# A change to a kernel

A Trainium2 kernel in raw Bass. Each change is traced through the code before it is run; then its result is given, and at the end why.

## The inputs

From the reference program:

~~~python
D_MODEL = 1024
BATCH = 1
SEQ = 512
DEPTH = 1
GRID_W = 64
HEAD_DIM = 64
NA_HEADS = 8
NA_WIN_H = 8
NA_WIN_W = 16
GQA_HEADS = 8
GQA_KV_HEADS = 2
Q_BLOCK = 128
ROPE_THETA = 10000.0
PEER_HEADS = 8
PEER_NKEYS = 128
PEER_EXPERTS = PEER_NKEYS * PEER_NKEYS
PEER_QDIM = 256
PEER_HALF = PEER_QDIM // 2
PEER_TOPK = 16
PEER_CHUNK = 128
EPS = 1e-6
NA_WIDTH = NA_HEADS * HEAD_DIM
GQA_Q_WIDTH = GQA_HEADS * HEAD_DIM
GQA_KV_WIDTH = GQA_KV_HEADS * HEAD_DIM
IN_SPLITS = (NA_WIDTH, NA_WIDTH, NA_WIDTH, GQA_Q_WIDTH, GQA_KV_WIDTH, GQA_KV_WIDTH, D_MODEL, D_MODEL)
IN_WIDTH = sum(IN_SPLITS)
IN_SPLIT_POINTS = tuple(int(p) for p in np.cumsum(IN_SPLITS)[:-1])
PLE_DIM = 256
D_MIX_SSD = D_MODEL
D_MIX_CONV = D_MODEL
D_MIX = D_MIX_SSD + D_MIX_CONV
SSD_HEAD_DIM = 64
SSD_HEADS = D_MIX_SSD // SSD_HEAD_DIM
SSD_GROUPS = 2
HEADS_PER_GROUP = SSD_HEADS // SSD_GROUPS
D_STATE = 64
SSD_CONV_W = 4
CHUNK = 128
SSD_CONV_DIM = D_MIX_SSD + 2 * SSD_GROUPS * D_STATE
SC_CONV_W = 3
def setup_inputs(seed=0):
    out = dict(first_inputs(seed))
    for name, value in second_inputs(seed + 1).items():
        if name != "x":
            out[name + "_2"] = value
    return out
def setup_inputs(seed=0):
    import zlib
    import numpy as np
    out = dict(_drawn_inputs(seed))
    spreads = {}
    factors = {'gqa_q_norm_g': 3.447, 'gqa_k_norm_g': 3.252, 'ssd_conv_b_2': 3.496, 'd_skip_2': 2.843}
    for name, (base, spread) in spreads.items():
        noise = np.random.default_rng([zlib.crc32(name.encode()), seed]).standard_normal(out[name].shape)
        drawn = base * np.exp(spread * noise) if base else spread * noise
        out[name] = jnp.asarray(drawn.astype(out[name].dtype))
    for name, factor in factors.items():
        out[name] = (out[name] * factor).astype(out[name].dtype)
    return out
~~~

## The kernel

This version passes the check below. Parts that the changes do not touch are left out, as marked.

~~~python
from contextlib import ExitStack
import numpy as np
import concourse.bass as bass
from concourse import mybir
F32 = mybir.dt.float32
F32R = mybir.dt.float32r
U32 = mybir.dt.uint32
BF16 = mybir.dt.bfloat16
ALU = mybir.AluOpType
ACT = mybir.ActivationFunctionType
AX = mybir.AxisListType.X
P = 128
SEQ = 512
TT = SEQ // P
D = 1024
KT = D // P
EPS = 1e-6
GRID_W = 64
DH = 64
HEADS = 8
WIN_H, WIN_W = 8, 16
ATT_W = HEADS * DH
KV_HEADS = 2
KEYS = 2 * P
KEY0 = (0, P // 2, P + P // 2, SEQ - KEYS)
ROPE_THETA = 10000.0
PK = 128
# ... lines 28 to 30 left out
SLOTS = PH * TOPK
GT = TT - 1
DT = TT - 1
DN = DT * P
RG = 5
PAIRS = 5 * TOPK
SCATTERED = 1
# ... lines 38 to 43 left out
Q_TOK = 32
Q_BLK = P // Q_TOK
# ... lines 46 to 58 left out
WBLK = 4096
RING = 3
B_QB, B_KVB, B_VA, B_KA, B_QA = range(5)
# ... lines 62 to 77 left out
PARTS = 4
PART = WBLK // PARTS
# ... lines 80 to 89 left out
LOW = HEADS // 2 * SEQ
# ... lines 91 to 97 left out
R_GQK = 0
R_DTB = R_GQK + ATT_W + KV_HEADS * DH
# ... lines 100 to 102 left out
def bc(ap, n):
    return ap.unsqueeze(len(ap.shape)).broadcast_to(list(ap.shape) + [n])
def by_col(ap):
    return ap.rearrange("p (r c) -> p c r", c=GRID_W)
def col_rows(ap):
    return ap.rearrange("p (c r) -> p c r", r=SEQ // GRID_W)
def mid(ap, n):
    return ap.unsqueeze(1).broadcast_to([ap.shape[0], n, ap.shape[1]])
class Core:
    def __init__(self, nc, ctx, t):
        self.nc, self.t = nc, t
        sb = lambda name, shape, dt=F32: ctx.enter_context(nc.sbuf_tensor(name, shape, dt))
        self.X = sb("x_res", [P, TT, D])
        self.XT = sb("XT", [P, KT, SEQ])
        self.tab = sb("tab_sb", [P, NTAB])
        self.cols = sb("cols_sb", [P, NCOL])
        self.rows = sb("rows_sb", [P, NROW])
        self.ss = sb("ss", [P, TT])
        self.ms = sb("ms", [P, TT])
        self.rn = sb("rn", [P, TT])
        self.ss2 = sb("ss2", [P, TT])
        self.ms2 = sb("ms2", [P, TT])
        self.rr = sb("rr", [P, TT])
        self.xn = self.XT[:].rearrange("p a b -> p (a b)").rearrange("p (t d) -> p t d", t=TT)
        self.half = sb("half", [P, 48])
        self.bank = [ctx.enter_context(nc.psum_tensor(f"bank{i}", [P, 512], F32)) for i in range(8)]
        self.w_loaded = [ctx.enter_context(nc.semaphore(f"w_loaded{i}")) for i in range(RING)]
        self.ur = sb("ur", [P, 2, KT * P])
        self.ar = sb("ar", [P, 2, SEQ])
# ... lines 132 to 135 left out
        self.steps = 0
        self.xhi, self.xlo, self.whi, self.wlo, self.stored = signals(nc, ctx, "x_hi x_lo w_hi w_lo o_stored")
        self.ident = self.tab[:, T_ID:T_ID + P]
        self.tri = self.tab[:, T_TRI:T_TRI + P]
        self.iota = self.tab[:, T_IOTA:T_IOTA + P]
# ... lines 141 to 146 stand in the diff
        x = self.kq[:, at:at + n]
# ... lines 148 to 153 stand in the diff
        sp.dma_start(self.W[:, b % RING, :], self.t["w_stream"][b]).then_inc(self.w_loaded[b % RING], 16)
    def link(self, dve, ins):
        self.steps += 1
        ins.then_inc(self.step, 1)
        dve.wait_ge(self.step, self.steps)
    def wait_w(self, pe, b):
        pe.wait_ge(self.w_loaded[b % RING], 16 * (b // RING + 1))
# ... lines 161 to 168 left out
def norm_sums(act, c, src, junk, made=None, at=0):
    for tt in range(TT):
        if made is not None:
            act.wait_ge(made, at + tt + 1)
        act.activation(junk[:, tt], src[:, tt], ACT.Square, accum_out=c.ss[:, tt:tt + 1]).then_inc(c.squared, 1)
def norm_rsqrt(pool, c, n):
# ... lines 175 to 177 left out
    pool.tensor_tensor(c.rn[:], c.ms[:], c.half[:, 0:TT], ALU.pow).then_inc(c.rooted, 1)
S_PROJECT, S_TURNED, S_MERGED, S_EXPERTS, S_PRE, S_CONV, S_SCAN, S_POST = (KT * i for i in range(8))
IN_PIECE = 512
IN_PIECES = [(b, part) for b in range(5) for part in range(4 if b == B_KVB else 8)]
# ... lines 182 to 192 left out
def transposes_pe(pe, c, src, n, order=range(TT)):
    for i, tt in enumerate(order):
# ... lines 195 to 201 left out
        for tt in range(TT):
            mm = pe.transpose(c.bank[kt % 4][:, tt * P:(tt + 1) * P], src[:, tt, kt * P:(kt + 1) * P], c.ident)
        mm.then_inc(c.turned, 1)
def halves_act(act, c, col, n, Xh, kts=range(KT)):
    for kt in kts:
        act.wait_ge(c.turned, n * KT + kt + 1)
        gain = 1.0 if col is None else c.cols[:, col + kt:col + kt + 1]
        act.activation(Xh[:, kt], c.bank[kt % 4][:], ACT.Copy, scale=gain).then_inc(c.xhi, 1)
def halves_dve(dve, c, col, n, Xh, Xl, kts=range(KT)):
    for kt in kts:
        dve.wait_ge(c.xhi, HALVES[n] + kt + 1)
        if col is None:
            dve.tensor_tensor(Xl[:, kt], c.bank[kt % 4][:], Xh[:, kt].bitcast(F32), ALU.subtract).then_inc(c.xlo, 1)
        else:
            dve.scalar_tensor_tensor(out=Xl[:, kt], in0=c.bank[kt % 4][:], scalar=c.cols[:, col + kt:col + kt + 1],
                                     in1=Xh[:, kt].bitcast(F32), op0=ALU.mult, op1=ALU.subtract).then_inc(c.xlo, 1)
def phase_project(c, a):
    nc, t = c.nc, c.t
    with ExitStack() as ctx:
        HN = a.y
        Xh, Xl = c.Xh, c.Xl
        Wh = [ctx.enter_context(nc.sbuf_tensor(f"Ih{i}", [P, IN_PIECE], F32R)) for i in range(3)]
        Wl = [ctx.enter_context(nc.sbuf_tensor(f"Il{i}", [P, IN_PIECE], F32R)) for i in range(3)]
        hs = ctx.enter_context(nc.sbuf_tensor("hs", [P, 3, 40], F32))
# ... lines 226 to 235 stand in the diff
        N = len(IN_PIECES)
        TURN = IN_PIECES.index((B_QA, 1))
        ends = {i: b for i, (b, part) in enumerate(IN_PIECES) if i + 1 == N or IN_PIECES[i + 1][0] != b}
        def piece(i):
            b, part = IN_PIECES[i]
            return c.W[:, b % RING, part * IN_PIECE:(part + 1) * IN_PIECE]
        def bank(g):
            return c.bank[4 * (1 - g // 4 % 2) + g % 4]
        def project_out(g, copy, sem):
            src = bank(g)
            i = g % 4
            if g < 4:
                copy(QK[:, i, 0:ATT_W], src[:], 1.0).then_inc(sem, 1)
# ... lines 249 to 261 stand in the diff
                sp.dma_start(c.X[:, tt], t["x"][tt * P:(tt + 1) * P, :]).then_inc(c.row_in[tt], 16)
            for to, name in ((c.tab, "tab"), (c.cols, "cols"), (c.rows, "rows")):
                sp.dma_start(to[:], t[name]).then_inc(c.const_in, 16)
            for b in range(RING):
# ... lines 266 to 272 stand in the diff
            sp.wait_ge(va_kept, 16)
        @block.scalar
        def _(act):
            copy = lambda o, i, s: act.activation(o, i, ACT.Copy, scale=s)
            def hi(i):
                c.wait_w(act, IN_PIECES[i][0])
                if i - 3 in ends:
                    act.wait_ge(grp, 4 * (ends[i - 3] + 1))
                elif i >= 3:
# ... lines 282 to 294 stand in the diff
            act.wait_ge(c.const_in, CONST_FIRST)
            halves_act(act, c, C_G1, T_FIRST, Xh, range(4))
            hi(0)
            halves_act(act, c, C_G1, T_FIRST, Xh, range(4, KT))
            hi(1)
            hi(2)
            for i in range(3, N):
# ... lines 302 to 326 stand in the diff
                dve.wait_ge(c.whi, i + 1)
                dve.tensor_tensor(Wl[i % 3][:], piece(i), Wh[i % 3][:].bitcast(F32), ALU.subtract).then_inc(c.wlo, 1)
# ... lines 329 to 336 stand in the diff
                dve.wait_ge(c.row_in[tt], 16)
                dve.tensor_tensor_reduce(HN[:, tt], c.X[:, tt], c.X[:, tt], 1.0, 0.0, ALU.mult, ALU.add, c.ss[:, tt:tt + 1]).then_inc(c.squared, 1)
            dve.wait_ge(c.rooted, N_FIRST + 1)
            for tt in range(TT):
# ... lines 341 to 350 left out
            out(B_QB)
# ... lines 352 to 355 left out
            dve.wait_ge(grp_a, SHARED // 2)
            dve.wait_ge(grp_d, SHARED // 2)
# ... lines 358 to 362 left out
            dve.tensor_reduce(rooted(hs[:, 0]), heads(S1), AX, ALU.add).then_inc(hstep, 1)
# ... lines 364 to 366 left out
            link(dve.tensor_tensor(flat(S1).rearrange("p (h w) -> p h w", w=DH), flat(QK).rearrange("p (h w) -> p h w", w=DH), bc(hs[:, 2], DH), ALU.mult))
            lo(20)
            link(dve.tensor_tensor(QK, S1, mid(c.rows[:, R_GQK:R_GQK + ATT_W + P], TT), ALU.mult))
            lo(21)
            lo(22)
            for tt in range(TT):
                cos = mid(c.tab[:, T_COS + tt * DH:T_COS + (tt + 1) * DH], HR)
                dve.tensor_tensor(S1[:, tt].rearrange("p (h w) -> p h w", w=DH), QK[:, tt].rearrange("p (h w) -> p h w", w=DH), cos, ALU.mult)
                halves = lambda x: x.rearrange("p (h s f w) -> p h s f w", s=2, f=2, w=DH // 4)
                sin = c.tab[:, T_SIN + tt * DH:T_SIN + (tt + 1) * DH].rearrange("p (s f w) -> p s f w", s=2, f=2)
                for f in range(2):
                    s_f = sin[:, :, f].unsqueeze(1).broadcast_to([P, HR, 2, DH // 4])
# ... lines 379 to 403 stand in the diff
            transposes_pe(pe, c, HN, T_FIRST)
            def products(i):
                b, part = IN_PIECES[i]
                width = 256 if b == B_KVB else 512
                ks = IN_PIECE // width
# ... lines 409 to 411 left out
                for n in range(4):
                    g = 4 * b + n
                    if part == 0:
                        if 4 + SHARED <= g:
                            pe.wait_ge(grp_a, g - 3 - SHARED // 2)
                        elif g >= 8:
                            pe.wait_ge(grp_d if g % 2 else grp_a, (g - 8) // 2 + 1)
                    for k2 in range(ks):
                        k = part * ks + k2
                        first, last = k == 0, k == KT - 1
                        if b in (B_KA, B_QA):
                            cut = slice(k2 * 512 + n * P, k2 * 512 + (n + 1) * P)
                            wh, wl, ps = Wh[i % 3][:, cut], Wl[i % 3][:, cut], bank(g)[:]
                            pe.matmul(ps, wh, Xh[:, k], start=first, stop=False)
                            pe.matmul(ps, wh, Xl[:, k], start=False, stop=False)
                            mm = pe.matmul(ps, wl, Xh[:, k], start=False, stop=last)
                        else:
                            cut = slice(k2 * width, (k2 + 1) * width)
                            wh, wl, ps = Wh[i % 3][:, cut], Wl[i % 3][:, cut], bank(g)[:, 0:width]
                            xh = Xh[:, k, n * P:(n + 1) * P]
                            pe.matmul(ps, xh, wh, start=first, stop=False)
                            pe.matmul(ps, xh, wl, start=False, stop=False)
                            mm = pe.matmul(ps, Xl[:, k, n * P:(n + 1) * P], wh, start=False, stop=last)
                    if i in ends:
                        mm.then_inc(grp, 1)
                    elif n == 3:
                        mm.then_inc(pieced, 1)
            for i in range(N):
# ... lines 440 to 452 stand in the diff
    UNITS = 2 * HEADS * TT
    PR = 4
    FREED_H, FREED_L = 3 * TT, 6 * TT + 2
    with ExitStack() as ctx:
        Pr = c.XT[:, 0:PR]
        PT = c.XT[:, PR:2 * PR].rearrange("p a (t w) -> p a t w", w=P)
        bias = ctx.enter_context(nc.sbuf_tensor("bias_sb", [P, 2, TT * KEYS], F32))
        vp_own = ctx.enter_context(nc.sbuf_tensor("v_cols", [P, TT - 1, ATT_W], F32))
        vp = [*(a.va[:, i] for i in range(TT)), *(vp_own[:, i] for i in range(TT - 1))]
        mx = ctx.enter_context(nc.sbuf_tensor("mx", [P, UNITS], F32))
        nm = ctx.enter_context(nc.sbuf_tensor("nm", [P, UNITS], F32))
        rs = ctx.enter_context(nc.sbuf_tensor("rs", [P, UNITS], F32))
        ri = ctx.enter_context(nc.sbuf_tensor("ri", [P, UNITS], F32))
        scored, maxed, negated, expd, turned, pt_a, pt_d, weighed, inverted, y_out, v_placed = signals(
            nc, ctx, "scored maxed negated expd turned2 pt_a pt_d weighed inverted y_out v_place")
        block = ctx.enter_context(nc.Block())
        psS, psT, psY = c.bank[0:3], c.bank[3:6], c.bank[6:8]
        @block.sync
        def _(sp):
            rows = t["va"].rearrange("(r c) d -> c r d", c=GRID_W)
            for at in range(2 * TT - 1):
                sp.dma_start(vp[at], rows[at * 8:at * 8 + 16]).then_inc(v_placed, 16)
            for h in range(HEADS):
# ... lines 476 to 481 stand in the diff
            return SEQ if u < HEADS * TT else KEYS
        def pt_copied(eng, u):
            eng.wait_ge(pt_d if u % 2 else pt_a, u // 2 + 1)
        @block.tensor
        def _(pe):
            for i in range(UNITS + 3):
                if i < UNITS:
                    at, q = divmod(i, TT)
# ... lines 490 to 500 stand in the diff
                    if u >= 3:
                        pt_copied(pe, u - 3)
                    for kt in range(width(u) // P):
                        mm = pe.transpose(psT[u % 3][:, kt * P:(kt + 1) * P], Pr[:, u % PR, kt * P:(kt + 1) * P], c.ident)
                    mm.then_inc(turned, 1)
                u = i - 3
                if 0 <= u < UNITS:
                    at, q = divmod(u, TT)
# ... lines 509 to 512 left out
                    if u == HEADS * TT:
# ... lines 514 to 523 left out
        def _(dve):
            for i in range(UNITS + 4):
                if i == FREED_L:
                    dve.wait_ge(c.whi, W_MERGE + 1)
                    dve.tensor_tensor(c.L[0], c.w(B_MERGE, KT * P).rearrange("p k c -> p (k c)"), c.H[0].bitcast(F32), ALU.subtract).then_inc(c.wlo, 1)
                u = i - 3
                if 0 <= u < UNITS and u % 2:
                    dve.wait_ge(turned, u + 1)
                    if u >= PR:
                        dve.wait_ge(weighed, u - PR + 1)
                    dve.tensor_copy(PT[:, u % PR].rearrange("p a b -> p (a b)")[:, 0:width(u)], psT[u % 3][:, 0:width(u)]).then_inc(pt_d, 1)
                if i < UNITS:
                    at, q = divmod(i, TT)
                    h = head(at)
                    dve.wait_ge(scored, i + 1)
                    if h < HEADS:
                        if q == 0:
                            dve.wait_ge(c.row_in[h % 2], 16 * (ROWS_BIAS[h % 2] + h // 2 + 1))
                        dve.wait_ge(turned, i - PR + 1)
                        dve.tensor_tensor_reduce(Pr[:, i % PR, 0:KEYS], psS[i % 3][:, 0:KEYS], bias[:, h % 2, q * KEYS:(q + 1) * KEYS], 1.0, LOWEST,
                                                 ALU.add, ALU.max, mx[:, i:i + 1]).then_inc(maxed, 1)
                        dve.wait_ge(maxed, i + 1 - HEADS * TT)
                        dve.tensor_scalar(nm[:, i:i + 1], mx[:, i:i + 1], -1.0, None, ALU.mult).then_inc(negated, 1)
                    else:
                        dve.tensor_reduce(nm[:, i:i + 1], psS[i % 3][:], AX, ALU.max, negate=True).then_inc(negated, 1)
                u = i - 4
                if u >= 0 and u % TT == TT - 1:
# ... lines 551 to 556 left out
                    dve.tensor_tensor(a.y[:, :, h * DH:(h + 1) * DH], psY[at % 2][:, 0:TT * DH].rearrange("p (t w) -> p t w", w=DH),
                                      bc(ri[:, cut], DH), ALU.mult).then_inc(y_out, 1)
        @block.scalar
        def _(act):
            for i in range(UNITS + 3):
                u = i - 3
                if 0 <= u < UNITS and u % 2 == 0:
                    act.wait_ge(turned, u + 1)
                    if u >= PR:
                        act.wait_ge(weighed, u - PR + 1)
                    act.activation(PT[:, u % PR].rearrange("p a b -> p (a b)")[:, 0:width(u)], psT[u % 3][:, 0:width(u)], ACT.Copy).then_inc(pt_a, 1)
                if i < UNITS:
                    act.wait_ge(negated, i + 1)
                    if PR <= i < HEADS * TT:
                        act.wait_ge(turned, i - PR + 1)
                    src = psS[i % 3][:] if i < HEADS * TT else Pr[:, i % PR, 0:KEYS]
                    act.activation(Pr[:, i % PR, 0:width(i)], src, ACT.Exp, bias=nm[:, i:i + 1], accum_out=rs[:, i:i + 1]).then_inc(expd, 1)
                if i == FREED_H:
                    c.wait_w(act, B_MERGE)
                    act.activation(c.H[0], c.w(B_MERGE, KT * P).rearrange("p k c -> p (k c)"), ACT.Copy).then_inc(c.whi, 1)
def phase_merge(c, a, gat, sca, ask):
    nc = c.nc
    with ExitStack() as ctx:
        sb = lambda name, shape, dt=F32: ctx.enter_context(nc.sbuf_tensor(name, shape, dt))
# ... lines 581 to 590 left out
        block = ctx.enter_context(nc.Block())
# ... lines 592 to 605 left out
        def hi(act, i):
            b, src = piece(i)
# ... lines 608 to 612 left out
            act.activation(Wh[i % 2], src, ACT.Copy).then_inc(c.whi, 1)
        def lo(dve, i):
            dve.wait_ge(c.whi, W_MERGE + i + 1)
            dve.tensor_tensor(Wl[i % 2], piece(i)[1], Wh[i % 2].bitcast(F32), ALU.subtract).then_inc(c.wlo, 1)
# ... lines 617 to 628 left out
        def _(pe):
# ... lines 630 to 662 left out
            for nh in range(2):
                for part in range(OP):
# ... lines 665 to 668 left out
                    for tt in range(TT):
                        tok, ps = slice(tt * P, (tt + 1) * P), c.bank[4 * nh + tt][:]
# ... lines 671 to 681 left out
        def _(act):
            hi(act, 1)
            hi(act, 2)
            for kt in range(KT):
                act.wait_ge(c.turned, T_MERGE * KT + kt + 1)
                o, i = turned(yh, kt)
                act.activation(o, i, ACT.Copy).then_inc(c.xhi, 1)
# ... lines 689 to 698 left out
            for k in range(KT):
                act.wait_ge(merged, k + 1)
                act.activation(Xh[:, k], mT[:, k], ACT.Copy).then_inc(c.xhi, 1)
# ... lines 702 to 716 left out
        def _(dve):
            def lo_merged(k):
                dve.wait_ge(c.xhi, S_MERGED + k + 1)
                dve.tensor_tensor(Xl[:, k], mT[:, k], Xh[:, k].bitcast(F32), ALU.subtract).then_inc(c.xlo, 1)
            lo(dve, 1)
            lo(dve, 2)
            for kt in range(KT):
                dve.wait_ge(c.xhi, S_TURNED + kt + 1)
                (o, i), (y_hi, _) = turned(yl, kt), turned(yh, kt, F32)
                dve.tensor_tensor(o, i, y_hi, ALU.subtract).then_inc(c.xlo, 1)
# ... lines 727 to 757 left out
class Early:
# ... lines 759 to 767 left out
        for half in range(2):
# ... lines 769 to 780 left out
    def hi(self, act, n):
# ... lines 782 to 786 left out
    def lo(self, dve, n):
        if n < PK:
            dve.wait_ge(self.hied, n + 1)
            dve.tensor_tensor(self.Ul[n % 2], self.raw[n % 3], self.Uh[n % 2].bitcast(F32), ALU.subtract).then_inc(self.loed, 1)
    def products(self, pe, n, bank, part=0, parts=1):
# ... lines 792 to 796 left out
        h, l, ps = self.Uh[r], self.Ul[r], c.bank[bank + r][:, 0:DN]
# ... lines 798 to 825 left out
        at = bass.IndirectOffsetOnAxis(ap=self.idx[:, s % SLOTS:s % SLOTS + 1], axis=0)
# ... lines 827 to 837 left out
class Scattered:
    ZERO = 512
    def __init__(self, c, ctx):
        self.c = c
        own = c.rows[:, R_GQK:R_GQK + 2 * SCATTERED * SLOTS].rearrange("p (f n s) -> p f n s", f=2, s=SLOTS)
# ... lines 843 to 856 left out
        at = bass.IndirectOffsetOnAxis(ap=self.place[:, n, s:s + 1], axis=0)
# ... lines 858 to 862 left out
class Asked:
# ... lines 864 to 868 left out
    def half(self, of, g):
        return of[g % 2].rearrange("p (k e) -> p k e", e=P)
    def hi(self, act, g):
# ... lines 872 to 876 left out
    def lo(self, dve, g):
        c = self.c
        dve.wait_ge(c.whi, W_QUERY + g + 1)
        dve.tensor_tensor(self.half(c.L, g), self.piece(g), self.half(c.H, g).bitcast(F32), ALU.subtract).then_inc(c.wlo, 1)
    def bank(self, g):
        return self.c.bank[4 + g % 4]
    def products(self, pe, g, halves=None):
# ... lines 884 to 887 left out
        h, l, ps = self.half(c.H, g), self.half(c.L, g), self.bank(g)[:]
# ... lines 889 to 895 left out
def phase_query(c, SC, early, gat, ask):
    nc = c.nc
    NQ = 2 * PH
    with ExitStack() as ctx:
        sb = lambda name, shape, dt=F32: ctx.enter_context(nc.sbuf_tensor(name, shape, dt))
        keys = sb("keys_sb", [P, NQ, PK])
        qT = sb("qT", [P, 2, SEQ])
        sg, sa, sd = signals(nc, ctx, "s_grp s_out_a s_out_d")
        block = ctx.enter_context(nc.Block())
# ... lines 905 to 934 left out
        def _(act):
            copy = lambda o, i: act.activation(o, i, ACT.Copy)
            def hi(g):
# ... lines 938 to 952 left out
            def lo(g):
                if g < NQ:
                    ask.lo(dve, g)
                else:
                    early.lo(dve, g - NQ)
# ... lines 958 to 969 left out
def phase_table(c, ijg, early, SC, gat, sca, block):
    nc, t = c.nc, c.t
    NQ = 2 * PH
    Q = 4
    S = 2 * Q
# ... lines 975 to 980 left out
    with ExitStack() as ctx:
# ... lines 982 to 988 left out
        at = [0]
# ... lines 990 to 995 left out
        S2 = view(NQ * PK)
# ... lines 997 to 1035 left out
        def _(sp):
# ... lines 1037 to 1039 left out
            def store(quarter):
                sp.wait_ge(copied, 2 * QSL * (quarter - 4 * SCATTERED + 1))
                for j in range(PIECES):
                    cut = slice(j * PK // PIECES, (j + 1) * PK // PIECES)
                    quads = slice(j * PK // PIECES // Q_BLK, (j + 1) * PK // PIECES // Q_BLK)
                    src = stage[quarter % 2][:, cut].rearrange("p (a b) t -> p a (b t)", b=Q_BLK)
# ... lines 1046 to 1104 left out
        def _(act):
# ... lines 1106 to 1121 left out
            def slices(tt, e):
                weigh(tt * NSL)
                for s in range(NSL):
# ... lines 1125 to 1130 left out
                    for q in range(2):
                        act.wait_ge(built, 2 * (j - J0) + q + 1)
                        tok = (2 * s + q) * Q % Q_TOK
# ... lines 1134 to 1139 left out
            def scored(n, e, done=0):
# ... lines 1141 to 1154 left out
        def _(dve):
# ... lines 1156 to 1292 left out
            def slices(tt, e):
                for j in range(tt * NSL, (tt + 1) * NSL):
                    r, tok = j % 2, j * S
# ... lines 1296 to 1319 left out
def phase_experts(c, early, gat, sca, block):
    nc, t = c.nc, c.t
    RV, RR, RA = 3, RAW, 8
# ... lines 1323 to 1330 left out
    with ExitStack() as ctx:
        sb = lambda name, shape, dt=F32: ctx.enter_context(nc.sbuf_tensor(name, shape, dt))
# ... lines 1333 to 1406 left out
        def _(pe):
# ... lines 1408 to 1411 left out
            def down(p, tt):
                r, tok = p % RV, slice(tt * P, (tt + 1) * P)
                for nh in range(2):
                    cut, ps = slice(nh * 512, (nh + 1) * 512), out_bank(tt, nh)[:]
# ... lines 1416 to 1552 left out
class Mixer:
    def __init__(self, nc, ctx):
        sb = lambda name, shape: ctx.enter_context(nc.sbuf_tensor(name, shape, F32))
# ... lines 1556 to 1564 left out
def phase_mixer_in(c, m_, raw, Xh, Xl):
    nc = c.nc
    with ExitStack() as ctx:
        sb = lambda name, shape, dt=F32: ctx.enter_context(nc.sbuf_tensor(name, shape, dt))
# ... lines 1569 to 1579 left out
        zero, grp, padded, convd, silud, dt_kept, dt_turned, dto, c_out, z_out, vdone, soft, sstep, last, rest = signals(
            nc, ctx, "n_zero n_grp n_padded n_convd n_silud n_dt_kept n_dt_turned n_dt_out n_c_out n_z_out n_done n_soft n_sstep n_last n_rest")
        block = ctx.enter_context(nc.Block())
# ... lines 1583 to 1674 left out
        def _(act):
            def hi(b):
# ... lines 1677 to 1735 left out
            def lo(b):
                if b <= NI:
                    dve.wait_ge(c.whi, W_PRE + b + 1)
                    dve.tensor_tensor(Wl[b % 2], raw.slot[b % RAW], Wh[b % 2].bitcast(F32), ALU.subtract).then_inc(c.wlo, 1)
# ... lines 1740 to 1823 left out
def phase_scan(c, m_, raw):
# ... lines 1825 to 1827 left out
    with ExitStack() as ctx:
        sb = lambda name, shape: ctx.enter_context(nc.sbuf_tensor(name, shape, F32))
# ... lines 1830 to 1849 left out
        own = sb("w_conv", [P, PARTS - 1, PART])
# ... lines 1851 to 1865 left out
        block = ctx.enter_context(nc.Block())
# ... lines 1867 to 1916 left out
        def _(pe):
# ... lines 1918 to 1935 left out
            def decays(v):
                cc, g = divmod(v, SG)
                rows, tok = slice(64 * g, 64 * g + 64), slice(cc * P, (cc + 1) * P)
# ... lines 1939 to 1946 left out
            def half(v):
                nh, tt = divmod(v, TT)
                tok = slice(tt * P, (tt + 1) * P)
                if v >= 2:
                    pe.wait_ge(half_out, v - 1)
                for k in range(KT):
                    if nh == 0 and k % 4 == 0:
                        pe.wait_ge(c.wlo, W_PRE + NI + k // 4 + 1)
                    elif nh == 1 and k % 2 == 0:
                        pe.wait_ge(c.wlo, W_CONV + k // 2 + 1)
                    cut, ps = slice(k * 512, (k + 1) * 512), c.bank[6 + v % 2][:]
                    pe.matmul(ps, m_.yh[:, k, tok], m_.wh[:, cut], start=k == 0, stop=False)
                    pe.matmul(ps, m_.yh[:, k, tok], m_.wl[:, cut], start=False, stop=False)
                    mm = pe.matmul(ps, m_.yl[:, k, tok], m_.wh[:, cut], start=False, stop=k == KT - 1)
                    if tt == TT - 1 and k % 2 == 1 and k < KT - 1:
                        mm.then_inc(freed, 1)
                mm.then_inc(halfd, 1)
            decays(0)
            for v in range(UN):
                cc, g = divmod(v, SG)
                rows, tok = slice(64 * g, 64 * g + 64), slice(cc * P, (cc + 1) * P)
# ... lines 1968 to 2007 left out
        def _(act):
            def hi(n, i, src):
# ... lines 2010 to 2013 left out
                act.activation(part(m_.wh, i), src, ACT.Copy).then_inc(c.whi, 1)
            raw.wait(act, NI + 1)
            act.activation(m_.wh[:, first], raw.slot[(NI + 1) % RAW], ACT.Copy).then_inc(c.whi, 1)
# ... lines 2017 to 2020 left out
            for cc in range(TT):
                act.wait_ge(turned, cc + 1)
                act.activation(m_.xs[:, cc, 0:512], c.bank[0][:], ACT.Copy).then_inc(x_out, 1)
                act.activation(bt[:, cc], c.bank[2][:, 0:P], ACT.Copy).then_inc(x_out, 1)
            for i in range(UN + 2):
# ... lines 2026 to 2043 left out
                if 1 <= i <= UN:
                    nh, tt = divmod(i - 1, TT)
                    act.wait_ge(halfd, i)
                    act.activation(m_.mx[:, tt, nh * 512:(nh + 1) * 512], c.bank[6 + (i - 1) % 2][:], ACT.Copy).then_inc(half_out, 1)
            for tt in range(TT):
                act.wait_ge(embedded, tt + 1)
                act.activation(emb[:, tt], c.bank[EMBED[tt]][:], ACT.Copy).then_inc(half_out, 1)
            halves_act(act, c, None, T_SCAN, m_.yh)
        @block.vector
        def _(dve):
            link = lambda ins: c.link(dve, ins)
            def lo(at, i, src):
                dve.wait_ge(c.whi, at + i + 1)
                dve.tensor_tensor(part(m_.wl, i), src, part(m_.wh, i).bitcast(F32), ALU.subtract).then_inc(c.wlo, 1)
# ... lines 2058 to 2066 left out
            dve.tensor_tensor(dst[:], acs[:, 1], acs[:, 0], ALU.subtract).then_inc(decs, 1)
            head = acs[:, 0].rearrange("p t (g h) -> p (t g) h", h=HG)
            link(dve.tensor_copy(hl[:, :, 0], head))
            dve.tensor_tensor(hl[:, :, 1], head, hl[:, :, 0].bitcast(F32), ALU.subtract).then_inc(decs, 1)
            dve.wait_ge(c.whi, W_PRE + NI + 2)
            dve.tensor_tensor(m_.wl[:, first], raw.slot[(NI + 1) % RAW], m_.wh[:, first].bitcast(F32), ALU.subtract).then_inc(c.wlo, 1)
# ... lines 2073 to 2138 left out
def phase_mixer_out(c, m_):
    nc, t = c.nc, c.t
    with ExitStack() as ctx:
# ... lines 2142 to 2153 left out
        block = ctx.enter_context(nc.Block())
# ... lines 2155 to 2171 left out
        def _(pe):
# ... lines 2173 to 2184 left out
            for g in range(GR):
                nh, tt = divmod(g, TT)
                tok = slice(tt * P, (tt + 1) * P)
                product(c.bank[4 * nh + tt][:], tok, W_SSD + nh * PARTS, nh, S_SCAN if g == 0 else None).then_inc(grp, 1)
# ... lines 2189 to 2199 left out
            for g in range(GR):
# ... lines 2201 to 2203 left out
                tok = slice(tt * P, (tt + 1) * P)
                product(c.bank[g % 4][:], tok, W_GATE + nh * PARTS, nh, S_POST if g == 0 else None).then_inc(gg, 1)
        @block.scalar
        def _(act):
            def hi(to, i, src):
                act.activation(part(to, i), part(src, i), ACT.Copy).then_inc(c.whi, 1)
# ... lines 2210 to 2232 left out
        def _(dve):
            def lo(to, hi, i, src, at):
                dve.wait_ge(c.whi, at + i + 1)
                dve.tensor_tensor(part(to, i), part(src, i), part(hi, i).bitcast(F32), ALU.subtract).then_inc(c.wlo, 1)
# ... lines 2237 to 2259 left out
            for g in range(GR):
                nh, tt = divmod(g, TT)
# ... lines 2262 to 2264 left out
                dve.wait_ge(gsig, g + 1)
                ps = c.bank[4 + g][:] if nh == 0 else emb[:, tt]
                c.link(dve, dve.tensor_tensor(gt[:, g % 2], ps, gt[:, g % 2], ALU.mult))
                dve.tensor_tensor(xs, xs, gt[:, g % 2], ALU.add).then_inc(xo, 1)
class Attention:
# ... lines 2270 to 2282 stand in the diff
        c = Core(nc, ctx, t)
        with ExitStack() as tmp:
            c.Xh, c.Xl = (tmp.enter_context(nc.sbuf_tensor(n, [P, KT, SEQ], F32R)) for n in ("XH", "XL"))
            c.shared(tmp)
            gat = Gathered(c, tmp)
            early = Early(c, tmp)
            ask = Asked(c, tmp)
            sca = Scattered(c, tmp)
            joint = ExitStack()
            with ExitStack() as half:
                c.ring(half, "W1")
# ... lines 2294 to 2323 left out
        if upto < 10:
            dumped = ctx.enter_context(nc.semaphore("dumped"))
            with nc.Block() as block:
                @block.sync
                def _(sp):
                    sp.dma_start(t["out"].rearrange("(t p) d -> p t d", p=P), c.X[:] if upto != 1 else c.XT[:].rearrange("p a b -> p (a b)").rearrange("p (t d) -> p t d", t=TT)).then_inc(dumped, 16)
# ... lines 2330 to 2333 left out
def _tables():
# ... lines 2335 to 2343 left out
    for tt in range(SCATTERED):
        tok = tt * P + np.arange(P)
# ... lines 2346 to 2348 left out
    tok = np.arange(SEQ)
# ... lines 2350 to 2359 left out
def _bias(rpb):
# ... lines 2361 to 2364 left out
    for q in range(TT):
        at, keys = np.arange(q * P, (q + 1) * P), np.arange(KEY0[q], KEY0[q] + KEYS)
# ... lines 2367 to 2379 left out
        at = 0
# ... lines 2381 to 2385 left out
    cut = lambda a, n: slice(a, a + n)
# ... lines 2387 to 2411 left out
    for at, v in ((C_G1, norm1_g[0]), (C_G2, norm2_g[0]), (C_GPRE, norm_pre_2[0]), (C_CB, ssd_conv_b_2[0])):
# ... lines 2413 to 2444 left out
~~~

## The check

Each version is built for the chip and then run in the instruction-level simulator with its race detector on. The run must end, and the outputs must be finite and agree with the reference within bounds. A version can fail by a data race, a semaphore race, a deadlock, NaN or inf, wrong values, a read of memory that it has not written, or a refusal by the build. The simulator fills memory that was never written with NaN and refuses most reads of bytes that still belong to an earlier tile. The race detector takes semaphore waits and drains, with what follows from them, as order. Queue order serves between TensorE's matmuls and transposes, except in the row-tile case below; on another engine it does not order a compute instruction's write after an earlier compute instruction's read, whatever the distance. It also counts as data races, when nothing orders them, two engines on one PSUM bank and 32-partition quadrant, reads included; two matmuls from different row tiles of one tiling mode into one bank and quadrant; and two Pool instructions in which different Q7 cores both read or both write the same 16 partitions, the cores being counted from each operand's start partition. A wait on an engine's compute instruction covers its earlier compute instructions. Most reads of SBUF or PSUM bytes last written under another tensor's name are refused, padding included.

## Change 1, to the kernel above

~~~diff
--- before.py
+++ after.py
@@ -141,6 +141,7 @@
     def shared(self, ctx):
         self.kq = ctx.enter_context(self.nc.sbuf_tensor("kq", [P, LOW + 4 * KT * P], F32))
         top = self.nc.sbuf_base
+        self.kq_at = top - (LOW + 4 * KT * P) * 4
         self.H, self.L = ([self.nc.alloc_sbuf_tensor_at(f"{n}{i}", [P, KT * P], F32R, offset=top - (at - i) * KT * P * 4)[:] for i in range(2)]
                           for n, at in (("H", 4), ("L", 2)))
     def low(self, at, n, dt=F32):
@@ -148,6 +149,7 @@
         return x if dt == F32 else x.bitcast(dt)
     def ring(self, ctx, name):
         self.W = ctx.enter_context(self.nc.sbuf_tensor(name, [P, RING, WBLK], F32))
+        self.W_at = self.nc.sbuf_base - RING * WBLK * 4
     def w(self, b, n, cols=P):
         return self.W[:, b % RING, 0:n].rearrange("p (k c) -> p k c", c=cols)
     def load_w(self, sp, b):
@@ -226,10 +228,10 @@
         WIDE = TT * (ATT_W + P)
         QK, S1 = (a.kq[:, i * WIDE:(i + 1) * WIDE].rearrange("p (t w) -> p t w", t=TT) for i in range(2))
         S2 = a.y[:, :, P:P + ATT_W + P]
-        KR = a.y[:, :, 0:P]
+        KR = a.y[:, :, 2 * ATT_W - 2 * P:].rearrange("p t (h c w) -> p t h c w", c=2, w=DH)
         (grp, grp_a, grp_d, set0, hstep, roped, rturn, rout, rout_d, va_kept, pieced) = signals(
             nc, ctx, "grp grp_a grp_d set0 hstep roped rturn rout rout_d va_kept pieced")
-        qpad = a.qz[:].rearrange("p h s -> p (h s)").rearrange("p (t h w) -> p t h w", t=TT, w=P)
+        TURNED = (4, 4, 2)
         block = ctx.enter_context(nc.Block())
         SHARED = 2 * TT
         HR = HEADS + KV_HEADS
@@ -249,13 +251,32 @@
             elif g < 8:
                 copy(QK[:, i, ATT_W:], src[:, 0:P], 1.0)
                 copy(a.vb[:, i], src[:, P:2 * P], 1.0).then_inc(sem, 1)
-            elif g < 12:
+            else:
                 copy(a.va[:, i], src[:], 1.0).then_inc(sem, 1)
-            elif g < 16:
-                copy(col_rows(a.kT[:, i]), by_col(src[:]), 1.0).then_inc(sem, 1)
+        def own(x):
+            return slice(DH * x, DH * (x + 1))
+        def local_hi(act, g):
+            to, scale = (a.kh, 1.0) if g < 16 else (a.qh, DH ** -0.5)
+            act.activation(col_rows(to[:, g % 4]), by_col(bank(g)[:]), ACT.Copy, scale=scale).then_inc(grp_a, 1)
+        def local_lo(dve, g):
+            hi, to, scale = (a.kh, a.kl, 1.0) if g < 16 else (a.qh, a.ql, DH ** -0.5)
+            dve.wait_ge(grp_a, g - 3)
+            dve.scalar_tensor_tensor(out=col_rows(to[:, g % 4]), in0=by_col(bank(g)[:]), scalar=scale, in1=col_rows(hi[:, g % 4].bitcast(F32)),
+                                     op0=ALU.mult, op1=ALU.subtract).then_inc(grp_d, 1)
+        def turned_hi(act, h):
+            act.wait_ge(rturn, h + 1)
+            to, scale = (a.qgh[:, h], DH ** -0.5) if h < HEADS else (a.kg[:, h - HEADS], 1.0)
+            act.activation(to, c.bank[h % 4][:], ACT.Copy, scale=scale).then_inc(rout, 1)
+        def turned_lo(dve, h):
+            dve.wait_ge(rout, h + 1)
+            if h < HEADS:
+                cut = own(h // 4)
+                dve.scalar_tensor_tensor(out=a.qgl[cut, h % 4], in0=c.bank[h % 4][cut, :], scalar=DH ** -0.5, in1=a.qgh[cut, h].bitcast(F32),
+                                         op0=ALU.mult, op1=ALU.subtract).then_inc(rout_d, 1)
             else:
-                copy(col_rows(a.qz[0:64, 2 * i]), by_col(src[0:64, :]), DH ** -0.5)
-                copy(col_rows(a.qz[64:128, 2 * i + 1]), by_col(src[64:128, :]), DH ** -0.5).then_inc(sem, 1)
+                n0 = h - HEADS
+                cut = own(1 - n0)
+                dve.tensor_tensor(a.kg[cut, n0], c.bank[h % 4][cut, :], a.kg[cut, n0].bitcast(F32), ALU.subtract).then_inc(rout_d, 1)
         @block.sync
         def _(sp):
             for tt in range(TT):
@@ -266,7 +287,8 @@
                 c.load_w(sp, b)
             for b in range(5):
                 sp.wait_ge(grp, 4 * (b + 1))
-                c.load_w(sp, b + RING)
+                if b != B_KA:
+                    c.load_w(sp, b + RING)
                 if b == B_VA:
                     sp.wait_ge(grp_a, 12 - SHARED // 2)
                     sp.dma_start(t["va"].rearrange("(t p) d -> p t d", p=P), a.va[:]).then_inc(va_kept, 16)
@@ -282,13 +304,16 @@
                     act.wait_ge(pieced, i - 2 - IN_PIECES[i - 3][0])
                 act.activation(Wh[i % 3][:], piece(i), ACT.Copy).then_inc(c.whi, 1)
             def out(b):
-                for g in range(4 * b, 4 * b + 4, 2 if b in (B_QB, B_KVB, B_QA) else 1):
+                for g in range(4 * b, 4 * b + 4, 2 if b in (B_QB, B_KVB) else 1):
                     act.wait_ge(grp, g + 1)
-                    if g == 12:
-                        act.wait_ge(roped, 1)
-                    if g == 16:
-                        act.wait_ge(set0, 4)
-                    project_out(g, copy, grp_a)
+                    if g < 12:
+                        project_out(g, copy, grp_a)
+                    else:
+                        if g == 12:
+                            act.wait_ge(roped, 1)
+                        if g == 16:
+                            act.wait_ge(rturn, HEADS + KV_HEADS)
+                        local_hi(act, g)
             for tt in range(0, TT, 2):
                 act.wait_ge(c.row_in[tt], 16)
                 act.activation(HN[:, tt], c.X[:, tt], ACT.Square, accum_out=c.ss[:, tt:tt + 1]).then_inc(c.squared, 1)
@@ -302,25 +327,20 @@
                 hi(i)
                 if i - 3 in ends:
                     out(ends[i - 3])
-                if i == TURN + 3:
-                    for h in range(0, HEADS, 2):
-                        act.wait_ge(rturn, h + 1)
-                        act.activation(a.qzb[:, h], c.bank[h % 4][:], ACT.Copy, scale=DH ** -0.5).then_inc(rout, 1)
-                    act.wait_ge(rturn, HEADS + 1)
-                    act.activation(a.kTb, c.bank[HEADS % 4][:], ACT.Copy).then_inc(rout, 1)
+                if 0 <= i - TURN - 3 < len(TURNED):
+                    at = i - TURN - 3
+                    for h in range(4 * at, 4 * at + TURNED[at]):
+                        turned_hi(act, h)
             out(B_QA)
         @block.gpsimd
         def _(pool):
             pool.memset(c.half[:], -0.5).then_inc(set0, 1)
-            pool.memset(a.qz[:], 0.0).then_inc(set0, 1)
-            pool.wait_ge(set0, 2)
+            pool.wait_ge(set0, 1)
             norm_rsqrt(pool, c, N_FIRST)
             pool.wait_ge(hstep, 1)
             pool.tensor_scalar(hs[:, 1], hs[:, 0], 1.0 / DH, EPS, ALU.mult, ALU.add).then_inc(set0, 1)
-            pool.wait_ge(set0, 3)
+            pool.wait_ge(set0, 2)
             pool.tensor_tensor(hs[:, 2], hs[:, 1], c.half[:, 0:40], ALU.pow).then_inc(hstep, 1)
-            pool.wait_ge(rturn, HEADS)
-            pool.memset(a.qz[:], 0.0).then_inc(set0, 1)
         @block.vector
         def _(dve):
             def lo(i):
@@ -329,8 +349,6 @@
             def out(b):
                 for g in range(4 * b + 1, 4 * b + 4, 2):
                     dve.wait_ge(grp, g + 1)
-                    if b == B_QA:
-                        dve.wait_ge(set0, 4)
                     project_out(g, lambda o, i, s: dve.tensor_scalar(o, i, s, None, ALU.mult), grp_d)
             link = lambda ins: c.link(dve, ins)
             for tt in range(1, TT, 2):
@@ -379,25 +397,25 @@
                     last = dve.tensor_tensor(halves(S2[:, tt])[:, :, :, f], halves(QK[:, tt])[:, :, :, 1 - f], s_f, ALU.mult)
                 lo(23 + tt)
             link(last)
-            dve.wait_ge(set0, 2)
             for tt in range(TT):
-                for n0 in range(KV_HEADS):
-                    o = qpad[:, tt, 4 * n0:4 * n0 + 4, 64 * n0:64 * n0 + 64]
-                    cut = slice(256 * n0, 256 * n0 + 256)
-                    dve.tensor_tensor(o, S1[:, tt, cut].rearrange("p (h w) -> p h w", w=DH),
-                                      S2[:, tt, cut].rearrange("p (h w) -> p h w", w=DH), ALU.add)
-                last = dve.tensor_tensor(KR[:, tt], S1[:, tt, ATT_W:], S2[:, tt, ATT_W:], ALU.add)
+                twice = lambda x, w: x[:, tt, 0:w].rearrange("p (h w) -> p h w", w=DH).unsqueeze(2).broadcast_to([P, w // DH, 2, DH])
+                dve.tensor_tensor(a.q_rows[:, tt], twice(S1, ATT_W), twice(S2, ATT_W), ALU.add)
+                keys = lambda x: x[:, tt, ATT_W:].rearrange("p (h w) -> p h w", w=DH).unsqueeze(2).broadcast_to([P, KV_HEADS, 2, DH])
+                last = dve.tensor_tensor(KR[:, tt], keys(S1), keys(S2), ALU.add)
                 if tt == 1:
                     lo(27)
             last.then_inc(roped, 1)
-            for i in range(28, TURN + 4):
+            for i in range(28, N):
                 lo(i)
-            for h in range(1, HEADS, 2):
-                dve.wait_ge(rturn, h + 1)
-                dve.tensor_scalar(a.qzb[:, h], c.bank[h % 4][:], DH ** -0.5, None, ALU.mult).then_inc(rout_d, 1)
-            for i in range(TURN + 4, N):
-                lo(i)
-            out(B_QA)
+                if i == TURN + 1:
+                    for g in range(12, 16):
+                        local_lo(dve, g)
+                if 0 <= i - TURN - 3 < len(TURNED):
+                    at = i - TURN - 3
+                    for h in range(4 * at, 4 * at + TURNED[at]):
+                        turned_lo(dve, h)
+            for g in range(16, 20):
+                local_lo(dve, g)
         @block.tensor
         def _(pe):
             pe.wait_ge(c.const_in, CONST_FIRST)
@@ -440,13 +458,15 @@
                 products(i)
                 if i == TURN:
                     pe.wait_ge(roped, 1)
-                    pe.wait_ge(grp_a, 12)
-                    for h in range(HEADS + 1):
-                        if h >= 4:
-                            pe.wait_ge(rout_d if h % 2 else rout, h // 2 - 1)
+                if 0 <= i - TURN < len(TURNED):
+                    for h in range(4 * (i - TURN), 4 * (i - TURN) + TURNED[i - TURN]):
+                        if h < 4:
+                            pe.wait_ge(grp_d, SHARED // 2 + h + 1)
+                        else:
+                            pe.wait_ge(rout_d, h - 3)
                         for tt in range(TT):
-                            src = qpad[:, tt, h] if h < HEADS else KR[:, tt]
-                            mm = pe.transpose(c.bank[h % 4][:, tt * P:(tt + 1) * P], src, c.ident)
+                            src = a.q_rows[:, tt, h] if h < HEADS else KR[:, tt, h - HEADS]
+                            mm = pe.transpose(c.bank[h % 4][:, tt * P:(tt + 1) * P], src.rearrange("p c w -> p (c w)"), c.ident)
                         mm.then_inc(rturn, 1)
 def phase_attend(c, a):
     nc, t = c.nc, c.t
@@ -476,6 +496,8 @@
                 if h >= 2:
                     sp.wait_ge(negated, TT * (HEADS + h - 1))
                 sp.dma_start(bias[:, h % 2], t["bias"][h]).then_inc(c.row_in[h % 2], 16)
+            sp.wait_ge(scored, UNITS)
+            c.load_w(sp, B_KA + RING)
         def head(at):
             return (at + HEADS) % (2 * HEADS)
         def width(u):
@@ -490,11 +512,18 @@
                     h = head(at)
                     if i >= 3:
                         pe.wait_ge(expd, i - 2)
+                    ps, tok = psS[i % 3][:, 0:width(i)], slice(q * P, (q + 1) * P)
                     if h < HEADS:
-                        qT, kT = a.qz[:, h], a.kT[:, h // 2, KEY0[q]:KEY0[q] + KEYS]
+                        cut, n, keys = slice(DH * (h % 2), DH * (h % 2 + 1)), h // 2, slice(KEY0[q], KEY0[q] + KEYS)
+                        pe.matmul(ps, a.qh[cut, n, tok], a.kh[cut, n, keys], start=True, stop=False)
+                        pe.matmul(ps, a.qh[cut, n, tok], a.kl[cut, n, keys], start=False, stop=False)
+                        mm = pe.matmul(ps, a.ql[cut, n, tok], a.kh[cut, n, keys], start=False, stop=True)
                     else:
-                        qT, kT = a.qzb[:, h - HEADS], a.kTb[:]
-                    pe.matmul(psS[i % 3][:, 0:width(i)], qT[:, q * P:(q + 1) * P], kT, start=True, stop=True).then_inc(scored, 1)
+                        n, g = divmod(h - HEADS, HEADS // KV_HEADS)
+                        cut = slice(DH * n, DH * (n + 1))
+                        pe.matmul(ps, a.qgh[:, h - HEADS, tok], a.kg[:, n], start=True, stop=False)
+                        mm = pe.matmul(ps, a.qgl[cut, g, tok], a.kg[cut, n], start=False, stop=True)
+                    mm.then_inc(scored, 1)
                 u = i - 2
                 if 0 <= u < UNITS:
                     pe.wait_ge(expd, u + 1)
@@ -2270,13 +2299,19 @@
     def __init__(self, c, ctx):
         self.y = ctx.enter_context(c.nc.sbuf_tensor("y", [P, TT, 2 * ATT_W], F32))
     def inputs(self, c, ctx):
-        sb = lambda name, shape: ctx.enter_context(c.nc.sbuf_tensor(name, shape, F32))
-        self.qz = sb("qz", [P, HEADS, SEQ])
+        half = lambda name, n, at: c.nc.alloc_sbuf_tensor_at(name, [P, n, SEQ], F32R, offset=at)[:]
+        pairs = HEADS // 2
+        block = pairs * SEQ * 4
+        qz = ctx.enter_context(c.nc.sbuf_tensor("qz", [P, TT * ATT_W * 2], F32))
+        at = c.nc.sbuf_base - 2 * block
+        self.q_rows = qz[:].rearrange("p (t h c w) -> p t h c w", t=TT, c=2, w=DH)
+        self.qh, self.ql = half("qh", pairs, at), half("ql", pairs, at + block)
         self.kq = c.kq
-        self.kT = self.kq[:, 0:HEADS // 2 * SEQ].rearrange("p (h s) -> p h s", s=SEQ)
-        self.qzb = self.kq[:, HEADS // 2 * SEQ:].rearrange("p (h s) -> p h s", s=SEQ)
+        own = c.W_at + B_KA % RING * WBLK * 4
+        self.kh, self.qgh = half("kh", pairs, c.kq_at), half("qgh", HEADS, c.kq_at + block)
+        self.qgl, self.kl = half("qgl", pairs, own), half("kl", pairs, own + block)
+        self.kg = ctx.enter_context(c.nc.sbuf_tensor("kg", [P, KV_HEADS, SEQ], F32R))
         self.va = c.ur[:].rearrange("p r (a w) -> p (r a) w", w=ATT_W)
-        self.kTb = c.ar[:, 0]
         self.vb = c.ar[:, 1].rearrange("p (t w) -> p t w", t=TT)
 def build(nc, t, upto=99):
     with ExitStack() as ctx:
~~~

### Trace

1. The diff, hunk by hunk.
 - `shared` and `ring`: record `kq_at` and `W_at`.
 - Project set-up: `KR` moves to `y` columns 768:1024 and `qpad` goes.
 - Outputs: `local_hi/lo` and `turned_hi/lo` replace the copies. They touch `grp_a`, `grp_d`, `rout`, `rout_d` and banks 0-7.
 - SP: block 6 is no longer loaded in project.
 - ACT: `out` changes, and the turned copies are spread over pieces 32-34.
 - Pool: both `qz` memsets go, so `set0` ends at 2.
 - DVE: doubled rows, then lo halves.
 - PE: transposes are split 4, 4, 2.
 - Attend: SP loads block 6 after `scored`; scores take three or two F32R matmuls.
 - `inputs`: `qh, ql, kh, kl, qgh, qgl` are placed by offset, and `kg` (4096 B) is new.

2. Addresses. `kq` has 2048+4096 floats, 24576 B. `kh` takes 4·512·4 = 8192 B from its start. `qgh` takes 16384 B and ends at its end. `qz` is 16384 B and `at = sbuf_base - 2 * block` is its start, computed before `kg` is allocated, so `qh` and `ql` fill it exactly. `B_KA % RING` = 0, so `qgl` and `kl` fill slot 0 of W (16384 B) exactly. `self.W_at` needs the ring first, and `c.ring(half, "W1")` is printed before the left-out phase calls. No placed buffer spills over.

3. Piece numbers. Blocks have 8, 4, 8, 8, 8 pieces, so N=36, the ends are 7, 11, 19, 27, 35, and TURN=29. `grp_a`: g=0,2,4,6 give 4, g=8..11 give 8, g=12..15 give 9..12, g=16..19 give 13..16. `local_lo` waits `g - 3`: 9 for g=12, 16 for g=19. `grp_d`: g=1,3,5,7 give 4, then 5..8 for g=12..15. PE waits `SHARED // 2 + h + 1` = 5..8. SP's 12-4 = 8 still means the `va` copies. All counts agree.

4. Does the new interleave deadlock? ACT at i=30 does `hi(30)` after `grp` 16, then `out(3)` after `roped`. PE `products(28)` needs `grp_a` 9..12 from that. DVE does lo(28), lo(29), lo(30) and then local_lo(12..15); lo(30) needs only `hi(30)`. PE finishes products(29) and takes h=0..3 at `grp_d` 5..8. ACT `hi(32)` needs products(29), then turned_hi(0..3); DVE follows with lo(32) and turned_lo(0..3). PE after products(30) waits `rout_d >= h-3` = 1..4 for h=4..7, which DVE gives without products(30). ACT and DVE at 33 need products(30), which precedes those transposes. PE after products(31) waits 5 and 6 for h=8,9, given at DVE i=33. At 34, `hi(34)` needs products(31), also issued earlier. The last trip, i=35, leads to g=16 waiting `rturn` 10, already reached. The order closes.

5. PSUM sharing. Banks 0-3 hold g=12..15. `local_lo` waits for `local_hi` of the same bank, and the transpose waits for `local_lo`. h=4 in bank 0 waits `rout_d` 1, which implies ACT's read through `dve.wait_ge(rout, h + 1)`. h=8 waits 5, h=9 waits 6. g=16..19 use banks 4-7 meanwhile, and products(28) waits `grp_a` 9..12, after g=8..11 were copied out. No bank is shared at one time.

6. Does `kl` race with reads of slot 0? DVE queue order does not order a write after an earlier read. `local_lo(12)` waits `grp_a` 9, that ACT instruction followed `grp` 13, and `grp` 13 is in products(27), which uses `Wl` of piece 27. PE's wait for that is in left-out lines 409-411. ACT's `hi(27)` is covered by `local_hi`, later on the same engine. `qgl` comes later behind `rout`. SP skips `b == B_KA`, so no DMA lands on them.

7. `kh` overwrites QK after `roped`, whose increment is DVE's last row sum. `qgh` follows `rturn`, which follows `roped`. `qh` waits for `rturn` 10, which covers all transposes of `q_rows`. `ql` waits `grp_a` 13, behind the same wait. Removed memsets: the row sums write all of `q_rows` (8 heads × 2 copies × 64 × 4 rows = 4096 floats), so no zero is needed. Pool's `set0` sequence is 1, then 2; every printed wait above 2 is gone.

8. `S2` spans `y` columns 128:768 and `KR` spans 768:1024, disjoint. The operands have three free dims, [8,2,64] and [2,2,64], within the three-dimensional tensor_tensor patterns that the Trainium skill (DVE: scalar operands, raw-bit mode) names. Each transpose source is 128 contiguous columns.

9. Arithmetic of the GQA score. Doubled rows give q in both partition halves. `kg[:, n0]` first holds hi(K) in both, then `cut = own(1 - n0)` becomes lo(K). `qgh · kg` over 128 rows is qh·kh + qh·kl. The second matmul uses `cut` = half n, where `kg` still holds hi, and `qgl[cut, g]`, written by head h with `own(h // 4)` and `h % 4`; h=5 gives half 1, slot 1, and divmod(5,4) = (1,1). The scale is on both q halves. Local head 5: half 1, pair 2, as the old `2 * i + 1` placement. Only lo·lo is dropped.

10. Do the 64-row matmuls collide across row tiles? Unit i and unit i-3 share a bank but are separated by `pe.wait_ge(expd, i - 2)`. Inside a local group all three use one cut. Inside a GQA group, 128 rows and then 64 rows at 0 or 64 meet in one bank: these are different tiling modes, while the rule names row tiles of one mode. The Trainium skill (TensorE) has matmuls start and end in program order. Whether the checker accepts the mixed order for n=1 keeps a small risk.

11. H and L over `qgh`. H[0] covers heads 0,1 (2048 B each) and is written at i=12 after scored 13. L[0] is 8192 B in, heads 4,5 (units 16-23), and is written at i=26 after scored 26. Both are safe.

12. Block 6. `sp.wait_ge(scored, UNITS)` = 64 covers every read of `kl` and `qgl`, and the load rewrites the whole slot under W's name. It is the third load of slot 0, so the count 48 stands. ACT waits for `B_MERGE` at i=12; if that were block 6 this would be a cycle. Its number is left out. Block 5, loaded at b=2, is the first after the five project blocks.

13. Space. `kg` adds 4096 B. The visible large buffers (X, XT, XH, XL, y and `qz` at 16 KiB each, `kq` 24, W 48, `ur` 8, `ar` 4) make 180 KiB. With `kg` and attend's roughly 15 KiB this is near 199 KiB, before tables, rows and left-out classes. The usable 208 KiB is close, and the total cannot be formed.

14. Weighing. No fault follows from the printed lines. The riskiest new access is `kl`/`qgl` in slot 0, closed by `if b != B_KA` and the wait on `scored` 64. Remaining risks are space for `kg`, the number of `B_MERGE`, and the mixed row modes. The forecast is a pass.

Verdict before the run: it passes the check (chance of passing: 75 in 100).

### Result

The version passed the check. It also gave the right result on a Trainium2 chip.

## Why change 1 passed

A near version read memory that it had not written, or went out of bounds:

~~~text
RuntimeError: Attempt to read data for sbuf tensor XL (id: 21) accessed memory that's potentially conflicting with
  - Pr_1108 (line 476, 
~~~

From that version to this one:

~~~diff
--- before.py
+++ after.py
@@ -115,5 +115,4 @@
         self.X = sb("x_res", [P, TT, D])
         self.XT = sb("XT", [P, KT, SEQ])
-        self.XT_at = nc.sbuf_base - KT * SEQ * 4
         self.tab = sb("tab_sb", [P, NTAB])
         self.cols = sb("cols_sb", [P, NCOL])
@@ -151,4 +150,5 @@
     def ring(self, ctx, name):
         self.W = ctx.enter_context(self.nc.sbuf_tensor(name, [P, RING, WBLK], F32))
+        self.W_at = self.nc.sbuf_base - RING * WBLK * 4
     def w(self, b, n, cols=P):
         return self.W[:, b % RING, 0:n].rearrange("p (k c) -> p k c", c=cols)
@@ -288,5 +288,6 @@
             for b in range(5):
                 sp.wait_ge(grp, 4 * (b + 1))
-                c.load_w(sp, b + RING)
+                if b != B_KA:
+                    c.load_w(sp, b + RING)
                 if b == B_VA:
                     sp.wait_ge(grp_a, 12 - SHARED // 2)
@@ -474,6 +475,6 @@
     FREED_H, FREED_L = 3 * TT, 6 * TT + 2
     with ExitStack() as ctx:
-        Pr, PT = (nc.alloc_sbuf_tensor_at(name, [P, PR, SEQ], F32, offset=c.Xl_at + i * PR * SEQ * 4)[:] for i, name in enumerate(("Pr", "PT")))
-        PT = PT.rearrange("p a (t w) -> p a t w", w=P)
+        Pr = c.XT[:, 0:PR]
+        PT = c.XT[:, PR:2 * PR].rearrange("p a (t w) -> p a t w", w=P)
         bias = ctx.enter_context(nc.sbuf_tensor("bias_sb", [P, 2, TT * KEYS], F32))
         vp_own = ctx.enter_context(nc.sbuf_tensor("v_cols", [P, TT - 1, ATT_W], F32))
@@ -496,4 +497,6 @@
                     sp.wait_ge(negated, TT * (HEADS + h - 1))
                 sp.dma_start(bias[:, h % 2], t["bias"][h]).then_inc(c.row_in[h % 2], 16)
+            sp.wait_ge(scored, UNITS)
+            c.load_w(sp, B_KA + RING)
         def head(at):
             return (at + HEADS) % (2 * HEADS)
@@ -2305,6 +2308,7 @@
         self.qh, self.ql = half("qh", pairs, at), half("ql", pairs, at + block)
         self.kq = c.kq
+        own = c.W_at + B_KA % RING * WBLK * 4
         self.kh, self.qgh = half("kh", pairs, c.kq_at), half("qgh", HEADS, c.kq_at + block)
-        self.qgl, self.kl = half("qgl", pairs, c.XT_at), half("kl", pairs, c.XT_at + block)
+        self.qgl, self.kl = half("qgl", pairs, own), half("kl", pairs, own + block)
         self.kg = ctx.enter_context(c.nc.sbuf_tensor("kg", [P, KV_HEADS, SEQ], F32R))
         self.va = c.ur[:].rearrange("p r (a w) -> p (r a) w", w=ATT_W)
@@ -2315,5 +2319,4 @@
         with ExitStack() as tmp:
             c.Xh, c.Xl = (tmp.enter_context(nc.sbuf_tensor(n, [P, KT, SEQ], F32R)) for n in ("XH", "XL"))
-            c.Xl_at = nc.sbuf_base - KT * SEQ * 4
             c.shared(tmp)
             gat = Gathered(c, tmp)
~~~

The easiest place to break is where the new low halves live. `qgl` and `kl` fill W slot 0 exactly (two halves of 8192 B). Two lines protect them: `if b != B_KA` keeps block 6 out of project, and `sp.wait_ge(scored, UNITS)` holds its load until all 64 units are scored. `load_w` then writes the entire slot under W's name, so the stale bytes of `kl` and `qgl` are gone before a reader that waits on block 6's load.

The near version put `qgl` and `kl` at `c.XT_at`, which pushed `Pr` and `PT` out of XT and onto XL as separate tensors at `c.Xl_at`. Its message says a read for `XL` met bytes conflicting with `Pr_1108`. That is the rule the check states: most reads of bytes last written under another tensor's name are refused. The reading instruction is not named; likely it is a later use of `c.Xl` over bytes not yet rewritten under that name.

Here `Pr = c.XT[:, 0:PR]` is a view of XT, so attend no longer leaves bytes in XL under `Pr`'s name. The rule comes from the check and the message. Whether the near version would be wrong on a chip is not run.

The trace in hindsight. The forecast was right. Step 12 decided it, with step 2's sizes and step 6's order: the last `scored` covers every read of `kl` and `qgl`, and the load rewrites all of slot 0, bringing its semaphore to 48.

Step 6 rested partly on left-out lines for PE's wait on `Wl`, and step 12 on the unprinted value of `B_MERGE`. Step 13 could not form the space total. The pass settles that the build has room and that no cycle arises. Step 10's doubt, 128-row and 64-row matmuls in one bank, is settled for the checker by the simulator run, and the right result on the chip shows no harm there.

To carry over. When a change places a new tensor by offset over an existing one, find the next read under the old name and the full rewrite under that name that comes before it. Check also that any deferred load waits for the last read of the placed tensor.
